# A change to a kernel

A Trainium2 kernel in Tile. Each change is traced through the code before it is run; then its result is given, and at the end why.

## The inputs

From the reference program:

~~~python
D_MODEL = 1024
BATCH = 1
SEQ = 256
DEPTH = 2
CHUNK = 64
Q_BLOCK = 128
SSD_HEADS = 8
SSD_HEAD_DIM = 64
SSD_WIDTH = SSD_HEADS * SSD_HEAD_DIM
SSD_GROUPS = 2
SSD_STATE = 128
SSD_CONV = 4
SSD_CHUNK = CHUNK
DIFF_HEADS = 4
DIFF_HEAD_DIM = 64
DIFF_V_DIM = 2 * DIFF_HEAD_DIM
DIFF_WIDTH = DIFF_HEADS * DIFF_V_DIM
ROT_DIM = DIFF_HEAD_DIM // 4
ROPE_THETA = 500000.0
MIX_WIDTH = SSD_WIDTH + DIFF_WIDTH
CONV_CH = SSD_WIDTH + 2 * SSD_GROUPS * SSD_STATE
QK_WIDTH = DIFF_HEADS * 2 * DIFF_HEAD_DIM
IN_SPLITS = (SSD_WIDTH, SSD_WIDTH + CONV_CH, SSD_WIDTH + CONV_CH + SSD_HEADS,
             SSD_WIDTH + CONV_CH + SSD_HEADS + QK_WIDTH,
             SSD_WIDTH + CONV_CH + SSD_HEADS + 2 * QK_WIDTH)
IN_COLS = SSD_WIDTH + CONV_CH + SSD_HEADS + 2 * QK_WIDTH + DIFF_WIDTH
D_FF = 2816
FFN_RES_WEIGHT = 0.5
DEEPNORM_ALPHA = (2 * DEPTH) ** 0.25
DEEPNORM_BETA = (8 * DEPTH) ** -0.25
N_SUB = 3
LN_EPS = 1e-5
~~~

The reference program's inputs, by name, type and shape:

~~~text
x: float32 [1, 256, 1024]
c: float32 [1, 1024]
positions: int32 [1, 256]
w_ada: float32 [2, 1024, 9216]
b_ada: float32 [2, 9216]
w_ffn_in: float32 [2, 2, 1024, 5632]
w_ffn_out: float32 [2, 2, 2816, 1024]
w_in: float32 [2, 1024, 3080]
conv_w: float32 [2, 4, 1024]
conv_b: float32 [2, 1024]
dt_bias: float32 [2, 8]
a_log: float32 [2, 8]
d_skip: float32 [2, 8]
ssd_norm_w: float32 [2, 512]
diff_lambda: float32 [2, 4, 64]
subln_w: float32 [2, 128]
w_out: float32 [2, 1024, 1024]
ln_g: float32 [2, 3, 1024]
ln_b: float32 [2, 3, 1024]
~~~

## The kernel

This version passes the check below. Parts that the changes do not touch are left out, as marked.

~~~python
import math
from contextlib import ExitStack
import numpy as np
import concourse.bass as bass
import concourse.tile as tile
from concourse import mybir
from concourse.masks import make_identity
from concourse._compat import with_exitstack
F32 = mybir.dt.float32
F32R = mybir.dt.float32r
I32 = mybir.dt.int32
AF = mybir.ActivationFunctionType
ALU = mybir.AluOpType
AX = mybir.AxisListType
PSUM = bass.MemoryType.PSUM
P = 128
D = 1024
KT = D // P
SEQ = 256
T = SEQ // P
DEPTH = 2
DFF = 2816
BC = 256
NB = DFF // BC
N_SUB = 3
ALPHA = (2 * DEPTH) ** 0.25
EPS = 1e-5
HEADS = 8
HD = 64
CHUNK = 64
ROPE_THETA = 500000.0
# ... lines 32 to 39 stand in the diff
    ctx: ExitStack,
    tc: tile.TileContext,
    x_in: bass.AP,
    c_in: bass.AP,
    positions: bass.AP,
    w_ada: bass.AP,
    b_ada: bass.AP,
    w_ffn_in: bass.AP,
# ... lines 48 to 61 left out
):
    nc = tc.nc
    V, S, G, PE = nc.vector, nc.scalar, nc.gpsimd, nc.tensor
    cp = ctx.enter_context(tc.tile_pool(name="cp", bufs=1))
    wp = ctx.enter_context(tc.tile_pool(name="wp", bufs=NW))
    rp = ctx.enter_context(tc.tile_pool(name="rp", bufs=NRAW))
    hp = ctx.enter_context(tc.tile_pool(name="hp", bufs=NDEF + LAG))
    tp = ctx.enter_context(tc.tile_pool(name="tp", bufs=2))
    sm = ctx.enter_context(tc.tile_pool(name="sm", bufs=3))
    pacc = ctx.enter_context(tc.tile_pool(name="pacc", bufs=2, space=PSUM))
    pgu = ctx.enter_context(tc.tile_pool(name="pgu", bufs=2, space=PSUM))
    pms = ctx.enter_context(tc.tile_pool(name="pms", bufs=2, space=PSUM))
    def wtile(shape, name, dt=F32):
        return wp.tile([P] + list(shape), dt, tag="w", name=name)
    def mps(name):
        return pms.tile([P, 512], F32, tag="ms", name=name)
    def gps(name):
        return pgu.tile([P, 512], F32, tag="gu", name=name)
    def aps(name):
        return pacc.tile([P, D], F32, tag="acc", name=name)
    def f(ap):
        return ap.bitcast(F32)
    def mm3(o, lh, ll, rh, rl, first, last):
        PE.matmul(o, lhsT=lh, rhs=rh, start=first, stop=False)
        PE.matmul(o, lhsT=lh, rhs=rl, start=False, stop=False)
        PE.matmul(o, lhsT=ll, rhs=rh, start=False, stop=last)
    def split(src, hi, lo):
        S.copy(hi, src)
        V.tensor_tensor(lo, src, f(hi), op=ALU.subtract)
    ident = cp.tile([P, P], F32, name="ident")
    make_identity(nc, ident)
    ones = cp.tile([P, P], F32, name="ones")
    G.memset(ones, 1.0)
    tri = cp.tile([P, P], F32, name="tri")
    G.affine_select(out=tri, in_=ones, compare_op=ALU.is_ge, fill=0.0, base=0,
                    pattern=[[1, P]], channel_multiplier=-1)
    gtm = cp.tile([P, P], F32, name="gtm")
    G.affine_select(out=gtm, in_=ones, compare_op=ALU.is_gt, fill=0.0, base=0,
                    pattern=[[-1, P]], channel_multiplier=1)
    neghalf = cp.tile([P, 16], F32, name="neghalf")
    G.memset(neghalf, -0.5)
    xs = cp.tile([P, T, D], F32, name="xs")
    uH = cp.tile([P, T, KT, P], F32R, name="uH")
    uL = cp.tile([P, T, KT, P], F32R, name="uL")
    def rstd(ms, n, name):
        r = sm.tile([P, 16], F32, tag="rs", name=name)
        G.tensor_tensor(r[:, :n], ms, neghalf[:, :n], op=ALU.pow)
        return r
    items = []
    pos = {"load": 0, "hi": 0, "lo": 0}
    raws, tiles, done = {}, {}, {}
    late = []
    def plan(kind, key, src):
        done[kind, key] = 2 * len(items) + 2
        items.append((kind, key, src))
    def issue_loads(upto):
        while pos["load"] < min(upto, len(items)):
            kind, key, src = items[pos["load"]]
            shape = [P, KT, BC] if kind == "cols" else [P, 2, D]
            raw = rp.tile(shape, F32, tag="raw", name=f"raw_{key}")
# ... lines 122 to 127 stand in the diff
        return raws[i][:, 4 * h:4 * h + 4, :] if kind == "cols" else raws[i][:, h, :]
    def hi_step():
# ... lines 130 to 136 stand in the diff
        hi = wtile(shape, f"h{key}_{h}", F32R)
        lo = wtile(shape, f"l{key}_{h}", F32R)
        tiles.setdefault((kind, key), []).append((hi, lo))
        S.copy(hi, raw_half(n))
        pos["hi"] += 1
        return True
    def hi(n):
        for _ in range(n):
            if pos["hi"] >= 2 * len(items) or pos["hi"] >= 2 * pos["load"] or not hi_step():
                return
    def step(n=1):
        for _ in range(n):
            k = pos["lo"]
            if k >= 2 * len(items):
                return
# ... lines 152 to 160 stand in the diff
                ht, lt = tiles[kind, key][h]
                V.tensor_tensor(lt, raw_half(k), f(ht), op=ALU.subtract)
            pos["lo"] += 1
            if h == 1:
                issue_loads(i + 1 + NRAW)
    def upto(kind, key):
        step(done[kind, key] - pos["lo"])
    def take(kind, key):
        upto(kind, key)
        return tiles.pop((kind, key))
    def flush():
        while late:
            late.pop(0)()
    cT = cp.tile([P, KT], F32, name="cT")
    bcol = []
    def setup_cond():
        crow = tp.tile([KT, P], F32, tag="row8", name="crow", bufs=1)
        nc.sync.dma_start(crow, c_in.rearrange("o (k p) -> (o k) p", p=P))
        brs = []
        for l in range(DEPTH):
            br = tp.tile([72, P], F32, tag=f"brow{l}", name=f"br{l}", bufs=1)
            brs.append(br)
            nc.sync.dma_start(br, b_ada[l].rearrange("(r p) -> r p", p=P))
        for t in range(T):
            nc.sync.dma_start(xs[:, t, :], x_in[0, t * P:(t + 1) * P, :])
        issue_loads(NRAW)
        pc = mps("pc")
        PE.transpose(pc[:, :KT], crow, ident[:KT, :KT])
        S.activation(cT, pc[:, :KT], AF.Silu)
        for l in range(DEPTH):
            pb = mps(f"pb{l}")
            PE.transpose(pb[:, :72], brs[l], ident[:72, :72])
            bt = cp.tile([P, 72], F32, name=f"bcol{l}")
# ... lines 194 to 201 stand in the diff
        return [(l, 3 * s + 2, q) for q in range(4)]
    def ada_step(key, raw, k):
        l, ch, q = key
        kt = 2 * q + k
        s, w = divmod(ch, 3)
        if kt == 0:
            adas[l, ch] = wtile([D], f"ada{l}_{ch}")
            if w == 2:
                G.memset(adas[l, ch], 0.0)
                nc.sync.dma_start(adas[l, ch][0:1, :], b_ada[l, ch * D:(ch + 1) * D].unsqueeze(0))
        acc = adas[l, ch]
        if kt == 0 and w < 2:
            V.tensor_scalar(acc, raw, cT[:, 0:1], None, op0=ALU.mult)
        else:
# ... lines 216 to 221 stand in the diff
            gr = wtile([D], f"gate{l}_{s}")
            gates[l, s] = gr
            half = 1.0 if s == 1 else 0.5
            for h in range(2):
                pp = mps(f"pg{l}_{s}_{h}")
# ... lines 227 to 320 stand in the diff
                fn()
        return gap
    H1 = lambda: hi(1)
    H2 = lambda: hi(2)
    ST = lambda: step(1)
    def form_a(o, t, w):
        for kt in range(KT):
            wh, wl = w[kt // 4]
            mm3(o, uH[:, t, kt, :], uL[:, t, kt, :], wh[:, kt % 4, :], wl[:, kt % 4, :], kt == 0, kt == KT - 1)
    def form_b(o, w, j):
        sl = slice(j * P, (j + 1) * P)
        for kt in range(KT):
            wh, wl = w[kt // 4]
            mm3(o, wh[:, kt % 4, sl], wl[:, kt % 4, sl], uH[:, :, kt, :], uL[:, :, kt, :], kt == 0, kt == KT - 1)
    class Ffn:
        def __init__(self, l, s, ada):
# ... lines 337 to 341 left out
            self.ada = list(ada)
        def plan_in(self, b):
            plan("cols", f"g{self.nm}_{b}", self.win[:, b * BC:(b + 1) * BC])
            plan("cols", f"u{self.nm}_{b}", self.win[:, DFF + b * BC:DFF + (b + 1) * BC])
        def plan_out(self, b):
            plan("rows", f"o{self.nm}_{b}", self.wout[b * BC:(b + 1) * BC, :])
        def plan(self):
            for b in range(NA):
                self.plan_in(b)
        def plan_rest(self):
            n = NB - NA - 1
            for b in range(NA, NB):
                self.plan_in(b)
                if b == NA:
                    for k in range(NA):
                        self.plan_out(k)
                else:
                    self.plan_out(b - 1)
                i = b - NA
                m = len(self.ada)
                lo_, hi_ = m * min(i, n) // n, m * min(i + 1, n) // n
                for a in self.ada[lo_:hi_]:
                    plan_ada(*a)
                self.mark = getattr(self, "mark", {})
                self.mark[b] = 2 * len(items)
            self.plan_out(NB - 1)
        def weights(self, b):
            return take("cols", f"g{self.nm}_{b}"), take("cols", f"u{self.nm}_{b}")
# ... lines 370 to 372 left out
        def evac(self, o, name):
            sg = tp.tile([P, BC], F32, tag="sg", name="sg" + name)
            S.activation(sg, o[:, 0:BC], AF.Silu)
# ... lines 376 to 378 left out
        def mm_a(self, t, b):
            if b not in self.wa:
                self.wa[b] = self.weights(b)
            o = gps(f"oa{self.nm}_{t}{b}")
# ... lines 383 to 385 left out
        def evac_a(self, t, b):
            self.oa[t, b] = self.evac(self.oa[t, b], f"a{self.nm}_{t}{b}")
        def turn_a(self, t, b):
            hf = self.oa.pop((t, b))
# ... lines 390 to 392 left out
            pt = mps(f"ph{self.nm}_{t}{b}")
            for j in range(2):
                PE.transpose(pt[:, j * P:(j + 1) * P], hf[:, j * P:(j + 1) * P], ident)
            ptv = pt[:, 0:BC].rearrange("p (j c) -> p j c", j=2)
            split(ptv, hH[:, :, t * P:(t + 1) * P], hL[:, :, t * P:(t + 1) * P])
        def start(self):
            for b in range(NA):
# ... lines 400 to 406 stand in the diff
                self.wos[b] = take("rows", f"o{self.nm}_{b}")
# ... lines 408 to 414 stand in the diff
        def out_both(self, b, j):
            self.out_mm(0, b, j)
            if b < NB - NDEF:
                self.out_mm(1, b, j)
        def rest(self, nxt):
            w0 = self.mark[NA]
            seq = [(1, b) for b in range(NA)]
            ev = [(0, b) for b in range(1, NA)] + seq
            prev = (0, 0)
            for i, (t, b) in enumerate(seq):
                self.mm_a(t, b)
                self.turn_a(*prev)
                self.evac_a(*ev[i])
                prev = ev[i]
                step((w0 - pos["lo"]) * (i + 1) // (len(seq) + 1))
                flush()
            for e in ev[len(seq):]:
                self.turn_a(*prev)
                self.evac_a(*e)
# ... lines 434 to 436 left out
            upto("rows", f"o{self.nm}_{0}")
# ... lines 438 to 440 left out
            rows = None
            for b in range(NA, NB):
                step(self.mark[b] - pos["lo"])
                w = self.weights(b)
                self.htile(b)
                if b == NB - 1:
                    rows = ln_rows(self.l, self.s)
                    target = done["rows", f"o{self.nm}_{b}"] + (4 if nxt else 0)
                else:
                    target = self.mark[b + 1]
                for j in range(2):
                    step((target - pos["lo"] + 1 - j) // (2 - j))
                    o = gps(f"ob{self.nm}_{b}{j}")
                    form_b(o[:, 0:BC], w[0], j)
                    form_b(o[:, BC:2 * BC], w[1], j)
                    self.out_both(b - 1, j)
                    hf = self.evac(o, f"b{self.nm}_{b}{j}")
# ... lines 458 to 468 stand in the diff
                return
            finish(self.l, self.s, 0, self.accs[0], rows, gaps({0: [H2], 1: [H1], 2: [ST], 3: [ST], 4: [ST], 5: [ST]}))
            nxt.start()
            finish(self.l, self.s, 1, self.accs[1], rows, gaps(nxt.gap1()))
    inv2pi = 1.0 / (2.0 * math.pi)
    cs_t = cp.tile([P, T, 2, 8], F32, name="cs_t")
    lam_t = cp.tile([P, DEPTH], F32, name="lam_t")
    nega = cp.tile([P, DEPTH * HEADS], F32, name="nega")
    dtb = cp.tile([P, DEPTH * HEADS], F32, name="dtb")
    dsk = cp.tile([P, DEPTH * HEADS], F32, name="dsk")
    def setup_mixer():
        inv = np.float32(ROPE_THETA) ** (-np.arange(8, dtype=np.float32) * np.float32(2.0) / np.float32(16))
        posi = sm.tile([P, T], I32, tag="posi", name="posi", bufs=1)
        for t in range(T):
            nc.sync.dma_start(posi[:, t:t + 1], positions[0:1, t * P:(t + 1) * P].rearrange("o p -> p o"))
        posf = sm.tile([P, T], F32, tag="posf", name="posf", bufs=1)
        V.tensor_copy(posf, posi)
        ang = sm.tile([P, T, 8], F32, tag="ang", name="ang", bufs=1)
        for j in range(8):
            V.tensor_scalar(ang[:, :, j], posf, float(inv[j]), None, op0=ALU.mult)
        MAGIC = 12582912.0
        kk = sm.tile([P, T, 8], F32, tag="kk", name="kk", bufs=1)
        V.tensor_scalar(kk, ang, inv2pi, None, op0=ALU.mult)
        V.tensor_scalar(kk, kk, MAGIC, None, op0=ALU.add)
        V.tensor_scalar(kk, kk, MAGIC, None, op0=ALU.subtract)
        c1 = 6.28125
        c2 = float(np.float32(np.float32((2 * math.pi - c1) * 2 ** 20).astype(np.int32)) / 2 ** 20)
        c3 = 2 * math.pi - c1 - c2
        for cc in (c1, c2, c3):
            V.scalar_tensor_tensor(ang, kk, -cc, ang, op0=ALU.mult, op1=ALU.add)
        V.tensor_scalar(ang, ang, 3.1415925, -3.1415925, op0=ALU.min, op1=ALU.max)
        S.activation(cs_t[:, :, 1, :], ang, AF.Sin)
        sh = sm.tile([P, T, 8], F32, tag="sh", name="sh", bufs=1)
        S.activation(sh, ang, AF.Sin, scale=0.5)
        V.tensor_tensor(sh, sh, sh, op=ALU.mult)
        V.tensor_scalar(cs_t[:, :, 0, :], sh, -2.0, 1.0, op0=ALU.mult, op1=ALU.add)
        nc.sync.dma_start(nega, a_log.rearrange("l h -> (l h)").partition_broadcast(P))
        nc.sync.dma_start(dtb, dt_bias.rearrange("l h -> (l h)").partition_broadcast(P))
        nc.sync.dma_start(dsk, d_skip.rearrange("l h -> (l h)").partition_broadcast(P))
        lt = wtile([DEPTH * 2, 2, 64], "dl")
        nc.sync.dma_start(lt.rearrange("p a b d -> p (a b d)"),
                          diff_lambda.rearrange("l r d -> (l r d)").partition_broadcast(P))
        S.activation(nega, nega, AF.Exp)
        V.tensor_scalar(nega, nega, -1.0, None, op0=ALU.mult)
        V.tensor_scalar(dsk, dsk, 0.5, None, op0=ALU.mult)
        V.tensor_tensor(lt[:, :, 0, :], lt[:, :, 0, :], lt[:, :, 1, :], op=ALU.mult)
        le = sm.tile([P, DEPTH * 2], F32, tag="le", name="le", bufs=1)
        V.tensor_reduce(le, lt[:, :, 0, :], axis=AX.X, op=ALU.add)
        S.activation(le, le, AF.Exp)
        for l in range(DEPTH):
            li = 0.8 - 0.6 * math.exp(-0.3 * l)
            V.tensor_tensor(lam_t[:, l:l + 1], le[:, 2 * l + 1:2 * l + 2], le[:, 2 * l:2 * l + 1], op=ALU.subtract)
# ... lines 521 to 527 stand in the diff
            self.qk = None
        def plan_cols(self, key, c0):
            plan("cols", key + self.nm, self.win[:, c0:c0 + BC])
        def plan(self):
# ... lines 532 to 543 stand in the diff
                plan("rows", f"w{q}{self.nm}", self.wo2d[q * 256:(q + 1) * 256, :])
        def proj(self, i, t):
            o = gps(f"oqk{self.nm}_{t}{i}")
            for j in range(2):
                k = 2 * i + j
                if k not in self.w:
                    self.w[k] = take("cols", f"qk{k}{self.nm}")
                form_a(o[:, j * BC:(j + 1) * BC], t, self.w[k])
            self.o[i, t] = o
        def evac(self, i, t):
            S.copy(self.qk[i][:, t, :], self.o.pop((i, t)))
        def start(self):
            self.qk = [wtile([T, 512], f"qk{self.nm}_{i}") for i in range(2)]
            for i in range(2):
                self.proj(i, 0)
        def gap1(self):
            return {1: [H1], 2: [lambda: self.evac(0, 0)], 3: [ST], 4: [ST]}
        def rest(self, nxt):
            mixer(self, nxt)
    def mixer(mx_, nxt):
        l, qk, nm = mx_.l, mx_.qk, mx_.nm
# ... lines 565 to 567 left out
        cvr = tp.tile([40, P], F32, tag="cvr", name="cvr" + nm, bufs=1)
        nc.sync.dma_start(cvr[0:32, :], conv_w[l].rearrange("i (c p) -> (i c) p", p=P))
        nc.sync.dma_start(cvr[32:40, :], conv_b[l].rearrange("(c p) -> c p", p=P))
        wdt = sm.tile([P, KT, HEADS], F32, tag="wdt", name="wdt" + nm, bufs=1)
        nc.sync.dma_start(wdt, win[:, DT0:DT0 + HEADS].rearrange("(k p) c -> p k c", p=P))
        snw = tp.tile([P, 512], F32, tag="snw", name="snw" + nm, bufs=1)
        nc.sync.dma_start(snw, ssd_norm_w[l].partition_broadcast(P))
        sbw = tp.tile([P, P], F32, tag="sbw", name="sbw" + nm, bufs=1)
        nc.sync.dma_start(sbw, subln_w[l].partition_broadcast(P))
        qkT = [wtile([4, SEQ], f"qkT{nm}_{i}") for i in range(2)]
        qT, kT = qkT
        def rope(i, t):
            qv = qk[i][:, t, :].rearrange("p (m d) -> p m d", m=8)
            tr = sm.tile([P, 4, 8, 8], F32, tag="rope", name=f"rope{nm}_{i}{t}", bufs=1)
            co = cs_t[:, t, 0, :].unsqueeze(1).broadcast_to([P, 8, 8])
            si = cs_t[:, t, 1, :].unsqueeze(1).broadcast_to([P, 8, 8])
# ... lines 584 to 589 left out
            V.tensor_tensor(t2, tr[:, 2], tr[:, 3], op=ALU.add)
        def turn_qk(i, t):
            pt = mps(f"pqk{nm}_{i}{t}")
            for p_ in range(4):
                PE.transpose(pt[:, p_ * P:(p_ + 1) * P], qk[i][:, t, p_ * P:(p_ + 1) * P], ident)
            S.copy(qkT[i][:, :, t * P:(t + 1) * P], pt.rearrange("p (a b) -> p a b", a=4))
        xcx = wtile([4, SEQ], "xcx" + nm)
        xcb = wtile([4, SEQ], "xcb" + nm)
        cv = sm.tile([P, 5, 8], F32, tag="cv", name="cv" + nm, bufs=1)
        xo = {}
        def xbc_mm(b):
            w = take("cols", f"c{b}{nm}")
            o = gps(f"oc{nm}_{b}")
# ... lines 603 to 627 left out
        def sx(name):
            return sm.tile(bcs, F32, tag="sx", name=name + nm, bufs=6)
# ... lines 630 to 673 left out
        at = {}
        def scores_mm(t):
            nk = (t + 1) * P
            if t == 0:
                sc = aps(f"sc{nm}_0").rearrange("p (j h k) -> p j h k", j=2, h=4)
                scv = [sc[:, 0], sc[:, 1]]
            else:
                scv = [aps(f"sc{nm}_1{j}").rearrange("p (h k) -> p h k", h=4) for j in range(2)]
            at[t] = scv
            for j in range(2):
                for h in range(4):
                    PE.matmul(scv[j][:, h, :], lhsT=qT[64 * j:64 * j + 64, h, t * P:(t + 1) * P],
                              rhs=kT[64 * j:64 * j + 64, h, 0:nk], start=True, stop=True)
        def softmax(t):
            nk = (t + 1) * P
            scv = at[t]
            pr = [wtile([4, nk], f"pr{nm}_{t}{j}") for j in range(2)]
            mx = sm.tile([P, 8], F32, tag="mx", name=f"mx{nm}_{t}", bufs=2)
            ssum = sm.tile([P, 8], F32, tag="ss", name=f"ss{nm}_{t}", bufs=2)
            for j in range(2):
                V.memset(scv[j][0:CHUNK, :, nk - CHUNK:nk], -1e30)
                V.tensor_reduce(mx[:, 4 * j:4 * j + 4], scv[j], axis=AX.X, op=ALU.max)
                V.tensor_scalar(mx[:, 4 * j:4 * j + 4], mx[:, 4 * j:4 * j + 4], -0.125, None, op0=ALU.mult)
                for h in range(4):
                    S.activation(pr[j][:, h, :], scv[j][:, h, :], AF.Exp, bias=mx[:, 4 * j + h:4 * j + h + 1],
                                 scale=0.125, accum_out=ssum[:, 4 * j + h:4 * j + h + 1])
            at[t] = pr, ssum
# ... lines 701 to 709 left out
        def turn_a(t):
            aT = wtile([T, 4, P], f"aT{nm}_{t}")
            for kt in range(t + 1):
                pt = mps(f"paT{nm}_{t}{kt}")
# ... lines 714 to 717 left out
        def av(t, vt):
# ... lines 719 to 724 left out
            sq = wtile([512], f"sqo{nm}_{t}")
# ... lines 726 to 745 left out
        def gram():
            g_ = wtile([2, 3, P], "gm" + nm)
            for g in range(2):
                Bt, Ct = xcb[:, g, :], xcb[:, 2 + g, :]
                pg = mps(f"pgm{nm}_{g}")
# ... lines 751 to 758 left out
        def turn_x(t):
            pt = mps(f"pxs{nm}_{t}")
# ... lines 761 to 770 left out
        def seg(t):
            am = ssd[t]
            mt = wtile([HEADS, P], f"mt{nm}_{t}")
            for g in range(2):
# ... lines 775 to 777 left out
                S.activation(mt[:, 4 * g:4 * g + 4, :], ps.rearrange("p (h k) -> p h k", h=4), AF.Exp)
            ssd[t] = mt
        def seg_mul(t):
            mt = ssd[t]
            for g in range(2):
                mg = mt[:, 4 * g:4 * g + 4, :]
                V.tensor_tensor(mg, mg, gm[:, g, t, :].unsqueeze(1).broadcast_to([P, 4, P]), op=ALU.mult)
        def carry():
            xe = wtile([512], "xe" + nm)
            V.tensor_tensor(h3(xe), h3(xd[:, 0, :]), hbc(ecs[:, 0:8]), op=ALU.mult)
            pf = mps("pf" + nm)
            for g in range(2):
                PE.matmul(pf[:, g * 256:(g + 1) * 256], lhsT=gm[:, g, 2, :], rhs=xe[:, g * 256:(g + 1) * 256],
                          start=True, stop=True)
            yo = wtile([512], "yo" + nm)
            V.tensor_tensor(h3(yo), h3(pf), hbc(ecs[:, 8:16]), op=ALU.mult)
            V.tensor_tensor(xk[:, 1, :], xk[:, 1, :], yo, op=ALU.add)
        yvt = []
        def y_mm(t):
            mt = ssd.pop(t)
            pd = mps(f"pd{nm}_{t}")
            for h in range(HEADS):
                PE.matmul(pd[:, h * HD:(h + 1) * HD], lhsT=mt[:, h, :], rhs=xd[:, t, h * HD:(h + 1) * HD],
                          start=True, stop=True)
            if not yvt:
                yvt.append(wtile([T, 512], "yv" + nm))
            V.tensor_tensor(yvt[0][:, t, :], pd, xk[:, t, :], op=ALU.add)
        def gate_z(t):
            o = zv.pop(("z", t))
            yv = yvt[0][:, t, :]
            zt = wtile([512], f"zt{nm}_{t}")
            S.activation(zt, o, AF.Tanh, scale=0.5)
            V.scalar_tensor_tensor(zt, zt, 1.0, o, op0=ALU.add, op1=ALU.mult)
            V.tensor_tensor(yv, yv, zt, op=ALU.mult)
            sy = sm.tile([P, 2], F32, tag="sy", name=f"sy{nm}_{t}")
            for g in range(2):
                gs = slice(g * 256, (g + 1) * 256)
                S.activation(zt[:, gs], yv[:, gs], AF.Square, accum_out=sy[:, g:g + 1])
            V.tensor_scalar(sy, sy, 0.25 / 256.0, EPS, op0=ALU.mult, op1=ALU.add)
            r = rstd(sy, 2, f"ry{nm}_{t}")
            y = yc(t, 0)
            for g in range(2):
                gs = slice(g * 256, (g + 1) * 256)
                V.scalar_tensor_tensor(y[:, gs], yv[:, gs], r[:, g:g + 1], snw[:, gs], op0=ALU.mult, op1=ALU.mult)
        def to_feature(t, half):
            y = yc(t, half)
            pt = mps(f"py{nm}_{t}{half}")
            for k in range(4):
                PE.transpose(pt[:, k * P:(k + 1) * P], y[:, k * P:(k + 1) * P], ident)
            split(pt.rearrange("p (k c) -> p k c", k=4), uH[:, t, 4 * half:4 * half + 4, :],
                  uL[:, t, 4 * half:4 * half + 4, :])
        wo = {}
        accs = {}
        def proj(t, half):
            if t not in accs:
                accs[t] = aps(f"acc{nm}_{t}")
            for k in range(4 * half, 4 * half + 4):
                if k // 2 not in wo:
                    wo[k // 2] = take("rows", f"w{k // 2}{nm}")
                wh, wl = wo[k // 2][k % 2]
                for h in range(2):
# ... lines 839 to 844 stand in the diff
        V.tensor_copy(cv.rearrange("p a b -> p (a b)"), pcv[:, :40])
        V.tensor_scalar(snw, snw, 0.5, None, op0=ALU.mult)
        V.tensor_scalar(sbw, sbw, 1.0 - lam_init, None, op0=ALU.mult)
        split(wdt, wdh, wdl)
# ... lines 849 to 862 stand in the diff
        xbc_mm(2)
# ... lines 864 to 887 stand in the diff
        tok_mm("v", 0)
        vt = wtile([T, 512], "vt" + nm)
        seg_pre(1)
        seg_mul(0)
        combine(1)
# ... lines 893 to 916 stand in the diff
        gate_z(1)
        proj(0, 1)
        to_feature(0, 0)
        rows = ln_rows(l, s)
        proj(0, 0)
        to_feature(1, 0)
        proj(1, 1)
        proj(1, 0)
        step(4)
# ... lines 926 to 957 stand in the diff
def kernel(**inputs):
    import numpy as _np
    import concourse.bacc as _bacc
    import concourse.tile as _tile
    from concourse import mybir as _mybir
    from concourse.bass_utils import run_bass_kernel_spmd as _run
    nc = _bacc.Bacc("TRN2", target_bir_lowering=False, num_devices=1)
    arrays, args = {}, []
    for name in _INS:
        a = _np.ascontiguousarray(inputs[name])
        arrays[f"in_{name}_dram"] = a
        args.append(nc.dram_tensor(f"in_{name}_dram", a.shape, _mybir.dt.from_np(a.dtype), kind="ExternalInput").ap())
    for i, (shape, dtype) in enumerate(_OUTS):
        dt = _mybir.dt.from_np(_np.dtype(dtype))
        args.append(nc.dram_tensor(f"out_{i}_dram", shape, dt, kind="ExternalOutput").ap())
# ... lines 973 to 977 left out
~~~

## The check

Each version is built for the chip and then run in the instruction-level simulator with its race detector on. The run must end, and the outputs must be finite and agree with the reference within bounds. A version can fail by a data race, a semaphore race, a deadlock, NaN or inf, wrong values, a read of memory that it has not written, or a refusal by the build. The simulator fills memory that was never written with NaN and refuses most reads of bytes that still belong to an earlier tile. Tile gives a tile its slot at its first write; tiles of one tag take their slots in the order in which the code first writes them, while other ready work may be reordered; a deadlock over slots is found when the kernel is built.

## Change 1, to the kernel above

~~~diff
--- before.py
+++ after.py
@@ -32,8 +32,8 @@
 Z0, X0, DT0, Q0, K0, V0 = 0, 512, 1536, 1544, 2056, 2568
 NA = 2
 NDEF = 3
-NW = 31
-NRAW = 3
+NW = 26
+NRAW = 4
 LAG = 1
 @with_exitstack
 def kernel_body(
@@ -122,6 +122,13 @@
             nc.sync.dma_start(raw, src.rearrange("(k p) c -> p k c", p=P))
             raws[pos["load"]] = raw
             pos["load"] += 1
+    sel = []
+    for h in range(2):
+        sl = cp.tile([P, P], F32, name=f"sel{h}")
+        G.memset(sl, 0.0)
+        G.memset(sl[32 * h:32 * h + 2, :], 1.0)
+        G.memset(sl[64 + 32 * h:65 + 32 * h, :], 1.0)
+        sel.append(sl)
     def raw_half(n):
         i, h = divmod(n, 2)
         kind = items[i][0]
@@ -130,7 +137,7 @@
         n = pos["hi"]
         i, h = divmod(n, 2)
         kind, key, _ = items[i]
-        if kind == "ada":
+        if kind in ("ada", "adp"):
             return False
         issue_loads(i + 1)
         shape = [4, BC] if kind == "cols" else [D]
@@ -152,9 +159,9 @@
             i, h = divmod(k, 2)
             kind, key, _ = items[i]
             issue_loads(i + 1)
-            if kind == "ada":
+            if kind in ("ada", "adp"):
                 pos["hi"] = max(pos["hi"], k + 1)
-                ada_step(key, raw_half(k), h)
+                (ada_step if kind == "ada" else adp_step)(key, raw_half(k), h)
             else:
                 if pos["hi"] <= k:
                     hi_step()
@@ -194,8 +201,8 @@
             V.tensor_copy(bt, pb[:, :72])
             bcol.append(bt)
     mods, gates, adas = {}, {}, {}
-    def plan_ada(l, ch, q):
-        plan("ada", (l, ch, q), w_ada[l, q * 256:(q + 1) * 256, ch * D:(ch + 1) * D])
+    def plan_ada(l, ch, q, pe=False):
+        plan("adp" if pe else "ada", (l, ch, q), w_ada[l, q * 256:(q + 1) * 256, ch * D:(ch + 1) * D])
     def plan_mod(l, s):
         return [(l, 3 * s + w, q) for w in range(2) for q in range(4)]
     def plan_gate(l, s):
@@ -216,6 +223,58 @@
             V.scalar_tensor_tensor(acc, raw, cT[:, kt:kt + 1], acc, op0=ALU.mult, op1=ALU.add)
         if kt == KT - 1:
             late.append(lambda: ada_post(l, s, w, adas.pop((l, ch))))
+    adp = {"free": None}
+    def adp_step(key, raw, k):
+        l, ch, q = key
+        kt = 2 * q + k
+        s, w = divmod(ch, 3)
+        if kt == 0:
+            if (l, s) == (0, 0):
+                adp[l, ch] = gps(f"adp{l}_{ch}")
+            elif adp["free"] is None:
+                two = aps(f"adp{l}_{ch}")
+                adp[l, ch], adp["free"] = two[:, 0:512], two[:, 512:1024]
+            else:
+                adp[l, ch], adp["free"] = adp["free"], None
+            V.memset(adp[l, ch], 0.0)
+        pa = adp[l, ch]
+        for h in range(2):
+            j = 32 * (2 * k + h)
+            PE.matmul(pa[j:j + 1, :], lhsT=cT[:, kt:kt + 1], rhs=raw[:, h * 512:(h + 1) * 512],
+                      start=(q == 0), stop=(q == 3), tile_position=(0, j))
+        if kt == KT - 1:
+            late.append(lambda: adp_post(l, s, w, adp.pop((l, ch))))
+    def adp_post(l, s, w, pa):
+        ch = 3 * s + w
+        cpy = wtile([512], f"adc{l}_{ch}")
+        S.copy(cpy, pa)
+        if w == 2:
+            gr = wtile([D], f"gate{l}_{s}")
+            gates[l, s] = gr
+            half = 1.0 if s == 1 else 0.5
+            for h in range(2):
+                c0 = ch * D + h * 512
+                nc.sync.dma_start(cpy[32 * h + 1:32 * h + 2, :], b_ada[l, c0:c0 + 512].unsqueeze(0))
+            for h in range(2):
+                pp = mps(f"pg{l}_{s}_{h}")
+                PE.matmul(pp, lhsT=sel[h], rhs=cpy, start=True, stop=True)
+                V.tensor_scalar(gr[:, h * 512:(h + 1) * 512], pp, 1.0, half, op0=ALU.add, op1=ALU.mult)
+            return
+        pp = mps(f"pm{l}_{ch}")
+        for k in range(KT):
+            PE.matmul(pp[:, k:k + 1], lhsT=cpy[:, (k % 4) * P:(k % 4 + 1) * P], rhs=sel[k // 4][:, 0:1],
+                      start=True, stop=True)
+        mod_cols(l, s, w, pp)
+    def mod_cols(l, s, w, pp):
+        ch = 3 * s + w
+        if w == 0:
+            mods[l, s] = sm.tile([P, 2, KT], F32, tag="mod", name=f"mod{l}_{s}", bufs=3)
+        md = mods[l, s]
+        bc = bcol[l][:, ch * KT:(ch + 1) * KT]
+        if w == 0:
+            V.tensor_tensor(md[:, 0, :], pp[:, :KT], bc, op=ALU.add)
+        else:
+            V.scalar_tensor_tensor(md[:, 1, :], pp[:, :KT], 1.0, bc, op0=ALU.add, op1=ALU.add)
     def ada_post(l, s, w, acc):
         ch = 3 * s + w
         if w == 2:
@@ -227,94 +286,109 @@
                 PE.matmul(pp, lhsT=ones, rhs=acc[:, h * 512:(h + 1) * 512], start=True, stop=True)
                 V.tensor_scalar(gr[:, h * 512:(h + 1) * 512], pp, 1.0, half, op0=ALU.add, op1=ALU.mult)
             return
-        if w == 0:
-            mods[l, s] = sm.tile([P, 2, KT], F32, tag="mod", name=f"mod{l}_{s}", bufs=3)
-        md = mods[l, s]
         pp = mps(f"pm{l}_{ch}")
         for k in range(KT):
             PE.matmul(pp[:, k:k + 1], lhsT=acc[:, k * P:(k + 1) * P], rhs=ones[:, 0:1], start=True, stop=True)
-        bc = bcol[l][:, ch * KT:(ch + 1) * KT]
-        if w == 0:
-            V.tensor_tensor(md[:, 0, :], pp[:, :KT], bc, op=ALU.add)
-        else:
-            V.scalar_tensor_tensor(md[:, 1, :], pp[:, :KT], 1.0, bc, op0=ALU.add, op1=ALU.add)
+        mod_cols(l, s, w, pp)
+    HALF = (slice(0, 512), slice(512, 1024))
+    def add2(a2, name):
+        nm_ = sm.tile([P, 1], F32, tag="nm", name="nm" + name)
+        V.tensor_scalar(nm_, a2[:, 0:1], a2[:, 1:2], -1.0 / D, op0=ALU.add, op1=ALU.mult)
+        return nm_
+    def sum_sq(src, nmean, junk, name):
+        ss = sm.tile([P, 2], F32, tag="css", name="ss" + name)
+        for h in range(2):
+            S.activation(junk[:, HALF[h]], src[:, HALF[h]], AF.Square, bias=nmean, accum_out=ss[:, h:h + 1])
+        return ss
     def rstd_of(ss, name):
-        ve = sm.tile([P, 1], F32, tag="ve", name="ve" + name)
-        V.tensor_scalar(ve, ss, 1.0 / D, EPS, op0=ALU.mult, op1=ALU.add)
-        return rstd(ve, 1, "r" + name)
-    def neg_mean(sm_, name):
-        nm_ = sm.tile([P, 1], F32, tag="nm", name="nm" + name)
-        V.tensor_scalar(nm_, sm_, -1.0 / D, None, op0=ALU.mult)
-        return nm_
-    def centred_sq(src, nmean, junk, name):
-        ss = sm.tile([P, 1], F32, tag="css", name="ss" + name)
-        S.activation(junk, src, AF.Square, bias=nmean, accum_out=ss)
-        return ss
-    def modulate(l, s, t, nmean, junk, gap):
-        md = mods[l, s]
+        ve = sm.tile([P, 2], F32, tag="ve", name="ve" + name)
+        V.tensor_scalar(ve[:, 0:1], ss[:, 0:1], ss[:, 1:2], 1.0 / D, op0=ALU.add, op1=ALU.mult)
+        V.tensor_scalar(ve[:, 1:2], ve[:, 0:1], EPS, None, op0=ALU.add)
+        return rstd(ve[:, 1:2], 1, "r" + name)
+    def standardise(l, s, t, nmean, ss, gap, turn):
         nm = f"m{l}_{s}_{t}"
-        ss = centred_sq(xs[:, t, :], nmean, junk, nm)
-        gap(2)
         r = rstd_of(ss, nm)
         gap(3)
         xn = wtile([D], "xn" + nm)
         pts = []
         for h in range(2):
-            hs = slice(512 * h, 512 * (h + 1))
-            V.tensor_scalar(xn[:, hs], xs[:, t, hs], nmean[:, 0:1], r[:, 0:1], op0=ALU.add, op1=ALU.mult)
-            pt = mps(f"pt{nm}_{h}")
+            V.tensor_scalar(xn[:, HALF[h]], xs[:, t, HALF[h]], nmean[:, 0:1], r[:, 0:1], op0=ALU.add, op1=ALU.mult)
+            pt = turn(h)
             pts.append(pt)
             for k in range(4):
                 kk = 4 * h + k
                 PE.transpose(pt[:, k * P:(k + 1) * P], xn[:, kk * P:(kk + 1) * P], ident)
         gap(4)
+        return pts
+    def modulate(l, s, t, pts, gap):
+        md = mods[l, s]
+        nm = f"m{l}_{s}_{t}"
         for h in range(2):
             u = tp.tile([P, 4, P], F32, tag="u", name=f"u{nm}_{h}")
             for k in range(4):
                 kk = 4 * h + k
-                S.activation(u[:, k, :], pts[h][:, k * P:(k + 1) * P], AF.Identity,
-                             bias=md[:, 0, kk:kk + 1], scale=md[:, 1, kk:kk + 1])
+                src = pts[h][:, k * P:(k + 1) * P]
+                if k < 2:
+                    S.activation(u[:, k, :], src, AF.Identity, bias=md[:, 0, kk:kk + 1], scale=md[:, 1, kk:kk + 1])
+                else:
+                    V.tensor_scalar(u[:, k, :], src, md[:, 1, kk:kk + 1], md[:, 0, kk:kk + 1],
+                                    op0=ALU.mult, op1=ALU.add)
             split(u, uH[:, t, 4 * h:4 * h + 4, :], uL[:, t, 4 * h:4 * h + 4, :])
             gap(5 + h)
-    def modulate_first(t, gap):
+    def first_stats(t):
         nm = f"i{t}"
-        s1 = sm.tile([P, 1], F32, tag="s1", name="s1" + nm)
-        V.tensor_reduce(s1, xs[:, t, :], axis=AX.X, op=ALU.add)
-        nmean = neg_mean(s1, nm)
-        modulate(0, 0, t, nmean, aps("jk" + nm), gap)
+        s1 = sm.tile([P, 2], F32, tag="s1", name="s1" + nm)
+        for h in range(2):
+            V.tensor_reduce(s1[:, h:h + 1], xs[:, t, HALF[h]], axis=AX.X, op=ALU.add)
+        nmean = add2(s1, nm)
+        two = aps("pt" + nm)
+        ss = sum_sq(xs[:, t, :], nmean, two, nm)
+        return standardise(0, 0, t, nmean, ss, gaps({}), lambda h: two[:, HALF[h]])
     def ln_rows(l, s):
         lg = wtile([D], f"lg{l}_{s}")
         nc.sync.dma_start(lg, ln_g[l, s].partition_broadcast(P))
         lb = wtile([D], f"lb{l}_{s}")
         nc.sync.dma_start(lb, ln_b[l, s].partition_broadcast(P))
-        return lg, lb
+        slb = sm.tile([P, 1], F32, tag="slb", name=f"slb{l}_{s}", bufs=2)
+        S.activation(lb, lb, AF.Identity, accum_out=slb)
+        return lg, lb, slb
     def next_sub(l, s):
         if s < N_SUB - 1:
             return l, s + 1
         return (l + 1, 0) if l < DEPTH - 1 else None
     def finish(l, s, t, acc, rows, gap):
-        lg, lb = rows
+        lg, lb, slb = rows
         nm = f"p{l}_{s}_{t}"
         fg = wtile([D], "fg" + nm)
         gap(0)
-        V.tensor_tensor(fg, acc, gates[l, s], op=ALU.mult)
-        s1 = sm.tile([P, 1], F32, tag="s1", name="s1" + nm)
-        V.scalar_tensor_tensor(fg, xs[:, t, :], ALPHA, fg, op0=ALU.mult, op1=ALU.add, accum_out=s1)
-        nmean = neg_mean(s1, nm)
-        ss = centred_sq(fg, nmean, acc, nm)
-        V.scalar_tensor_tensor(fg, fg, nmean[:, 0:1], lg, op0=ALU.add, op1=ALU.mult)
+        s1 = sm.tile([P, 2], F32, tag="s1", name="s1" + nm)
+        for h in range(2):
+            hs = HALF[h]
+            V.tensor_tensor(fg[:, hs], acc[:, hs], gates[l, s][:, hs], op=ALU.mult)
+            V.scalar_tensor_tensor(fg[:, hs], xs[:, t, hs], ALPHA, fg[:, hs], op0=ALU.mult, op1=ALU.add,
+                                   accum_out=s1[:, h:h + 1])
+        nmean = add2(s1, nm)
+        ss = sum_sq(fg, nmean, acc, nm)
+        sq = sm.tile([P, 1], F32, tag="sq1", name="sq" + nm)
+        V.scalar_tensor_tensor(fg, fg, nmean[:, 0:1], lg, op0=ALU.add, op1=ALU.mult, accum_out=sq)
         r = rstd_of(ss, nm)
         gap(1)
         nx = next_sub(l, s)
         if nx is None:
-            for h in range(2):
-                hs = slice(512 * h, 512 * (h + 1))
+            for hs in HALF:
                 V.scalar_tensor_tensor(xs[:, t, hs], fg[:, hs], r[:, 0:1], lb[:, hs], op0=ALU.mult, op1=ALU.add)
                 nc.sync.dma_start(out[0, t * P:(t + 1) * P, hs], xs[:, t, hs])
             return
-        s2 = sm.tile([P, 1], F32, tag="s2", name="s2" + nm)
-        V.scalar_tensor_tensor(xs[:, t, :], fg, r[:, 0:1], lb, op0=ALU.mult, op1=ALU.add, accum_out=s2)
-        modulate(nx[0], nx[1], t, neg_mean(s2, "q" + nm), acc, gap)
+        n2 = sm.tile([P, 2], F32, tag="n2", name="n2" + nm)
+        V.tensor_scalar(n2[:, 0:1], sq, r[:, 0:1], slb[:, 0:1], op0=ALU.mult, op1=ALU.add)
+        V.tensor_scalar(n2[:, 1:2], n2[:, 0:1], -1.0 / D, None, op0=ALU.mult)
+        for hs in HALF:
+            V.scalar_tensor_tensor(xs[:, t, hs], fg[:, hs], r[:, 0:1], lb[:, hs], op0=ALU.mult, op1=ALU.add)
+        nmean = n2[:, 1:2]
+        ss = sum_sq(xs[:, t, :], nmean, acc, "q" + nm)
+        gap(2)
+        pts = standardise(nx[0], nx[1], t, nmean, ss, gap, lambda h: mps(f"pt{nm}_{h}"))
+        modulate(nx[0], nx[1], t, pts, gap)
     def gaps(table):
         def gap(i):
             for fn in table.get(i, ()):
@@ -400,7 +474,7 @@
                 self.mm_a(0, b)
         def gap1(self):
             return {1: [H1], 2: [lambda: self.evac_a(0, 0)], 3: [ST], 4: [ST]}
-        def out_mm(self, t, b, j):
+        def out_mm(self, t, b, j, halves=(0, 1)):
             if self.accs[t] is None:
                 self.accs[t] = aps(f"acc{self.nm}_{t}")
             if b not in self.wos:
@@ -408,7 +482,7 @@
             hH, hL = self.hts[b]
             wh, wl = self.wos[b][j]
             tk = slice(t * P, (t + 1) * P)
-            for h in range(2):
+            for h in halves:
                 cs = slice(h * 512, (h + 1) * 512)
                 mm3(self.accs[t][:, cs], hH[:, j, tk], hL[:, j, tk], wh[:, cs], wl[:, cs],
                     b == 0 and j == 0, b == NB - 1 and j == 1)
@@ -458,11 +532,13 @@
                     hH, hL = self.hts[b]
                     split(hf, hH[:, j, :], hL[:, j, :])
                     flush()
-            for j in range(2):
-                self.out_mm(0, NB - 1, j)
-            for b in range(NB - NDEF, NB):
+            for h in range(2):
                 for j in range(2):
-                    self.out_mm(1, b, j)
+                    self.out_mm(0, NB - 1, j, (h,))
+            for h in range(2):
+                for b in range(NB - NDEF, NB):
+                    for j in range(2):
+                        self.out_mm(1, b, j, (h,))
             if nxt is None:
                 for t in range(T):
                     finish(self.l, self.s, t, self.accs[t], rows, gaps({}))
@@ -521,7 +597,7 @@
             V.tensor_scalar(lam_t[:, l:l + 1], lam_t[:, l:l + 1], li, None, op0=ALU.subtract)
     class Mixer:
         def __init__(self, l, ada):
-            self.l, self.ada = l, list(ada)
+            self.l, self.ada = l, ada
             self.win, self.wo2d = w_in[l], w_out[l]
             self.nm = f"x{l}"
             self.w, self.o = {}, {}
@@ -532,12 +608,15 @@
             for i, c0 in enumerate((Q0, Q0 + BC, K0, K0 + BC)):
                 self.plan_cols(f"qk{i}", c0)
         def plan_rest(self):
-            for b in (2, 3, 0, 1):
+            early, ada = self.ada
+            for n, b in enumerate((2, 3, 0, 1)):
                 self.plan_cols(f"c{b}", X0 + b * BC)
+                for a in early[2 * n:2 * n + 2]:
+                    plan_ada(*a, pe=True)
             for i in range(2):
                 self.plan_cols(f"v{i}", V0 + i * BC)
-            for a in self.ada:
-                plan_ada(*a)
+            for a in ada:
+                plan_ada(*a, pe=True)
             for i in range(2):
                 self.plan_cols(f"z{i}", Z0 + i * BC)
             for q in (2, 3, 0, 1):
@@ -839,6 +918,8 @@
                     cs = slice(h * 512, (h + 1) * 512)
                     mm3(accs[t][:, cs], uH[:, t, k, :], uL[:, t, k, :], wh[:, cs], wl[:, cs],
                         half == 1 and k == 4, half == 0 and k == 3)
+        def cols(n):
+            upto("cols", n + nm)
         mx_.proj(0, 1)
         pcv = mps("pcv" + nm)
         PE.transpose(pcv[:, :40], cvr, ident[:40, :40])
@@ -849,14 +930,14 @@
         rope(0, 0)
         mx_.evac(1, 0)
         turn_qk(0, 0)
-        step(2)
+        cols("c2")
         rope(1, 0)
         mx_.proj(1, 1)
         mx_.w = {}
         turn_qk(1, 0)
         mx_.evac(0, 1)
         rope(0, 1)
-        step(2)
+        cols("c3")
         dtp = dt_mm()
         mx_.evac(1, 1)
         rope(1, 1)
@@ -864,24 +945,25 @@
         turn_qk(0, 1)
         turn_qk(1, 1)
         dt_finish(*dtp)
-        step(2)
+        cols("c0")
         xbc_evac(2)
         scores_mm(0)
         xbc_mm(3)
         softmax(0)
-        step(2)
+        cols("c1")
         xbc_evac(3)
-        scores_mm(1)
         xbc_mm(0)
         cums()
-        softmax(1)
-        step(2)
+        cols("v0")
+        flush()
         xbc_evac(0)
+        scores_mm(1)
         gm = gram()
         xbc_mm(1)
+        softmax(1)
         seg_pre(0)
         combine(0)
-        step(2)
+        cols("v1")
         xbc_evac(1)
         turn_a(0)
         seg(0)
@@ -893,24 +975,23 @@
         S.copy(vt[:, 0, :], zv.pop(("v", 0)))
         turn_x(0)
         turn_x(1)
-        step(2)
         seg(1)
         y_mm(0)
         tok_mm("v", 1)
+        cols("z0")
         seg_mul(1)
         turn_a(1)
         S.copy(vt[:, 1, :], zv.pop(("v", 1)))
         av(0, vt)
         carry()
-        step(2)
+        cols("z1")
         y_mm(1)
-        upto("cols", f"z0{nm}")
         tok_mm("z", 0)
         flush()
         av(1, vt)
         gate_z(0)
         to_feature(0, 1)
-        step(2)
+        upto("rows", f"w2{nm}")
         tok_mm("z", 1)
         to_feature(1, 1)
         upto("rows", f"w3{nm}")
@@ -926,32 +1007,29 @@
         finish(l, s, 0, accs[0], rows, gaps({0: [H2], 1: [H1], 2: [ST], 3: [ST], 4: [ST], 5: [ST]}))
         nxt.start()
         finish(l, s, 1, accs[1], rows, gaps(nxt.gap1()))
-    if True:
-        subs = []
-        for l in range(DEPTH):
-            m = [plan_mod(l, s) for s in range(N_SUB)]
-            g = [plan_gate(l, s) for s in range(N_SUB)]
-            if l + 1 < DEPTH:
-                after = plan_mod(l + 1, 0) + plan_gate(l + 1, 0)
-            else:
-                after = []
-            first = m[1] + g[0] + m[2] if l == 0 else m[1] + m[2]
-            subs += [Ffn(l, 0, first), Mixer(l, g[1]), Ffn(l, 2, g[2] + after)]
-        for a in plan_mod(0, 0):
-            plan_ada(*a)
-        n0 = 2 * len(items)
-        for sub in subs:
-            sub.plan()
-            sub.plan_rest()
-        setup_cond()
-        step(n0)
-        flush()
-        setup_mixer()
-        modulate_first(0, gaps({3: [H1]}))
-        subs[0].start()
-        modulate_first(1, gaps(subs[0].gap1()))
-        for i, sub in enumerate(subs):
-            sub.rest(subs[i + 1] if i + 1 < len(subs) else None)
+    subs = []
+    for l in range(DEPTH):
+        m = [plan_mod(l, s) for s in range(N_SUB)]
+        g = [plan_gate(l, s) for s in range(N_SUB)]
+        after = plan_mod(l + 1, 0) if l + 1 < DEPTH else []
+        subs += [Ffn(l, 0, m[1] + g[0]), Mixer(l, (m[2], g[1])), Ffn(l, 2, g[2] + after)]
+    for a in plan_mod(0, 0):
+        plan_ada(*a, pe=True)
+    n0 = 2 * len(items)
+    for sub in subs:
+        sub.plan()
+        sub.plan_rest()
+    setup_cond()
+    pts = [first_stats(t) for t in range(T)]
+    step(n0)
+    flush()
+    setup_mixer()
+    hi(2)
+    modulate(0, 0, 0, pts[0], gaps({}))
+    subs[0].start()
+    modulate(0, 0, 1, pts[1], gaps({5: [lambda: subs[0].evac_a(0, 0)]}))
+    for i, sub in enumerate(subs):
+        sub.rest(subs[i + 1] if i + 1 < len(subs) else None)
 _INS = ['x', 'c', 'positions', 'w_ada', 'b_ada', 'w_ffn_in', 'w_ffn_out', 'w_in', 'conv_w', 'conv_b',
         'dt_bias', 'a_log', 'd_skip', 'ssd_norm_w', 'diff_lambda', 'subln_w', 'w_out', 'ln_g', 'ln_b']
 _OUTS = [((1, 256, 1024), 'float32')]
~~~

### Trace

1. The hunks, in order.
- `NW` 31 to 26 (tag "w"), `NRAW` 3 to 4 (tag "raw").
- New `sel[0]`, `sel[1]` in `cp`, written by GpSimd memsets.
- `hi_step` and `step` gain the kind "adp"; `plan_ada` gains `pe`.
- New `adp_step` (PSUM tags "gu", "acc"; one-partition matmuls with `tile_position=(0, j)`), `adp_post` (tags "w", "ms"), `mod_cols`.
- Statistics per half: `add2`, `sum_sq`, `rstd_of`; `standardise`, `modulate` (Scalar and Vector), `first_stats`, `slb`, `finish`.
- `out_mm` gains `halves`; the FFN tail is reordered.
- Mixer: `ada` becomes `(early, ada)`, `cols()` replaces `step(2)`, `scores_mm(1)` and `softmax(1)` move.
- Top level: new `subs` lists, `first_stats` before `step(n0)`.

2. Which ada chunks are planned? With `g[s] = plan_gate(l, s)` giving chunk 3s+2:
- Old code, layer 0: `m[1] + g[0] + m[2]`, then `g[1]`, then `g[2] + after`, where `after` held `plan_mod(1,0) + plan_gate(1,0)`.
- New code, every layer: `m[1] + g[0]`, then `(m[2], g[1])`, then `g[2] + after`, where `after` is `plan_mod(l+1, 0)` only.
- `g[0]` of layer 1 is now planned in `Ffn(1, 0)`, so every gate and mod is still planned once.
- `plan_rest` spreads 12 items over n = 8 trips (b = 2..9). Trip b = 9 has lo 10, hi 12; `step(self.mark[9] - ...)` runs the last, and the `flush()` after `split` posts it before `finish`.
- For layer 0, `g[2] + after` is also 12 items; mod (1,0) is posted at b = 9, ahead of `modulate`. Coverage holds.

3. The `sel` memsets. For h = 0: rows 0:2 and 64:65. For h = 1: rows 32:34 and 96:97. All starts are multiples of 32. The zeroing and the ones touch the same tile, so Tile orders them.

4. `adp_step` arithmetic. kt = 2q + k; `raw_half` gives `raws[i][:, h, :]`, rows q·256 + k·128 + p, matching `cT[:, kt]`.
- j = 32(2k + h): (k0,h0) 0, (k0,h1) 32, (k1,h0) 64, (k1,h1) 96.
- Each of the four groups has `start=(q == 0)` and `stop=(q == 3)`.
- Does a later start wipe an earlier group? The Trainium skill (PSUM — Partial Sum Buffer) states that a first matmul clears the bits of its bank only in the quadrants it writes, and that groups in different quadrants are independent. Each j owns a quadrant, so the four sums survive.
- The output starts at partition j and the column tile is j, so the tile position agrees with the operand.
- `V.memset(adp[l, ch], 0.0)` covers all 128 partitions, so `S.copy(cpy, pa)` reads zeros elsewhere, not NaN.

5. `adp_post`. For w < 2, column k uses `cpy[:, (k%4)*P:...]` against `sel[k//4][:, 0:1]`. For k = 0..3 this adds rows 0, 1, 64; row 1 is zero, and rows 0 and 64 are the two k-parities of half 0. For k = 7 it adds rows 32, 33, 96 at columns 384..511, feature 896 + p. For w = 2 the bias is written by DMA to rows 1 and 33 after the copy, and `lhsT=sel[h]` adds it once to every partition. The values match `ada_post`.

6. PSUM slots at start-up.
- "acc" (2 slots): both `first_stats` tiles, held until `modulate(0,0,t)`.
- Chunks (0,0) and (0,1) take the two "gu" slots and are released by `S.copy` in `flush()`, before `mm_a(0,0)` and `mm_a(0,1)`.
- `evac_a(0,0)` at gap 5 frees one "gu" slot for `mm_a(1,0)`.
- `two` is junk for `sum_sq`, then overwritten whole by eight transposes. No cycle forms.

7. "acc" slots in the mixer. Plan order: c2, ch6 q0 q1, c3, ch6 q2 q3, c0, ch7 q0 q1, c1, ch7 q2 q3, v0, v1, ch5 q0..3, z0.
- `cols("c3")` first writes tile A (`two`); the previous `accs[0]`, `accs[1]` were read by `finish` earlier in code.
- `cols("c1")` gives ch7 A's second half and sets "free" to None. `scores_mm(0)` takes slot two, and `softmax(0)` ends it.
- `cols("v0")` ends ch7; `flush()` copies both halves and A is released. Only then does `scores_mm(1)` take two slots, which is the reason for its move.
- `cols("z0")` runs ch5: tile B is taken after `softmax(1)`, and `adp["free"]` becomes B[:, 512:1024]. The `flush()` after `tok_mm("z", 0)` posts only ch5.

8. The leftover half. After the mixer of layer 0, `adp["free"]` still holds B's second half; nothing resets it. The FFN items use `plan_ada(*a)` without `pe`, so the next "adp" item is (1, 6, 0) in the mixer of layer 1. There `adp["free"] is None` is false, and `adp[l, ch], adp["free"] = adp["free"], None` makes `V.memset` and the matmuls write B again.
- A tile is released after all its accessors, so B now keeps one "acc" slot from layer 0's mixer to layer 1's mixer.
- In between, `proj(0,1)` writes `accs[0]` into the other slot, and `proj(1,1)` first writes `accs[1]`, which needs a slot while B and `accs[0]` are live.
- `accs[0]` is last touched in `finish(l, s, 0, ...)` by `sum_sq(xs..., acc, "q"...)` on Scalar, later in code. Can it run first? It needs `proj(0,0)`, "w" slots and `ln_rows`, not `accs[1]`, so other ready work may move ahead and this place may resolve.

9. The same shortage in `Ffn(0, 2)`. One free slot serves `accs[0]` and `accs[1]`.
- `out_both(0, 0)` writes `accs[0]`, then `out_mm(1, 0, 0)` first writes `accs[1]`, which waits for the release of `accs[0]`, that is, after `out_mm(0, 10, ·)` and `finish`.
- `hp` has `NDEF + LAG` = 4 slots. `hts[b]` is read by `out_mm(1, b, j)`, so `hts[0..3]` cannot be released until `accs[1]` exists. A fifth hidden tile of that tag cannot be written, yet `accs[0]` needs `hts[4..10]` to finish. The lines of `htile` are left out.
- The printed "w" pool gives the same cycle without them: each `wos[b]` is four tiles read by `out_mm(1, b, ·)`; b = 0..7 hold 32 tiles against 26 slots.
- B cannot yield either: its later writes need (1, 6, 0), whose raw slot follows the loads of this FFN, whose splits need "w" slots. The cycle is closed on every schedule.

10. Remaining places.
- `n2` forms -(r·sq + slb)/D, the negated mean of the new `xs`; `slb` comes from an in-place Identity with `accum_out`.
- `rstd_of` and `add2` use an fp32 pointer scalar and a constant; the Vector branch of `modulate` has one PSUM tensor input and two fp32 pointer scalars.
- The reordered tails keep `b == 0 and j == 0` as start and (10, 1) as stop per half.
- SBUF: "w" drops 5 × 4 KiB, raw adds 8 KiB, `sel` adds 1 KiB, so the total shrinks by 11 KiB.
- Whether 26 "w" slots suffice elsewhere depends on lines left out; a shortage there would also be a deadlock.

11. Weighing. Steps 3 to 7 and 10 show no wrong value, unwritten read or illegal operand. Steps 8 and 9 show B pinned across a whole layer, leaving one "acc" slot for two interleaved accumulators, with a cycle through the "w" tiles. This holds on every schedule and is found at build time, before any simulation. The forecast is a deadlock over slots.

Verdict before the run: it deadlocks (chance of passing: 6 in 100).

### Result

The version deadlocked.

~~~text
DeadlockException: Deadlock detected!
Tile accx0_1_3822 (needed by I-3823, InstMatmult from kernel.py::85) is waiting for a slot of tag 'acc' of pool 'pacc' (bufs=2); all of that tag's slots are held by accx0_0_3733, adp0_5_3444.
Tile lu02_0_1_3886 (needed by I-3888, InstTensorTensor from kernel.py::169) is waiting for a slot of tag 'w' of pool 'wp' (bufs=26); all of that tag's slots are held by gate0_1_3594, hg02_0_0_3871, hg02_0_1_3875, hu02_0_0_3881, hu02_0_1_3885, hw0x0_0_3771, hw0x0_1_3775, hw1x0_0_3793, hw1x0_1_3797, hw2x0_0_3645, hw2x0_1_3649, hw3x0_0_3711, hw3x0_1_3715, lb0_1_3767, lg02_0_0_3872, lg02_0_1_3876, lg0_1_3765, lu02_0_0_3882, lw0x0_0_3772, lw0x0_1_3776, lw1x0_0_3794, lw1x0_1_3798, lw2x0_0_3646, lw2x0_1_3650, lw3x0_0_3712, lw3x0_1_3716.
Tile raw_u02_2_3889 (needed by I-3890, InstDMACopy from kernel.py::122) is waiting for a slot of tag 'raw' of pool 'rp' (bufs=4); all of that tag's slots are held by raw_g02_1_3779, raw_g02_2_3879, raw_u02_0_3719, raw_u02_1_3801.
If the tiles on a line above must be live at the same time, raise bufs= for their tag or give some of them another tag.
  line 1051, in kernel: with _tile.TileContext(nc) as tc:
~~~

## Trying a fix

Step 8 found this fault. `adp0_5_3444` is its tile B, kept by the leftover `adp["free"]`; with `accx0_0_3733` it holds both "acc" slots, so `accx0_1_3822` waits already in the mixer, before step 9's place. The full "w" and "raw" tags are named beside it.

~~~diff
--- before.py
+++ after.py
@@ -234,5 +234,5 @@
             elif adp["free"] is None:
                 two = aps(f"adp{l}_{ch}")
-                adp[l, ch], adp["free"] = two[:, 0:512], two[:, 512:1024]
+                adp[l, ch], adp["free"] = two[:, 0:512], two[:, 512:1024] if w < 2 else None
             else:
                 adp[l, ch], adp["free"] = adp["free"], None
~~~

Chunk 5 has w = 2, so its tile leaves no spare half and is released after the copy in `flush()`, before `proj(0, 1)`. Chunks 6 and 7 still share a tile, and chunk 6 of layer 1 takes a fresh one. Once `accx0_1` is written, the sixteen "w" tiles of `wo` can go. A shortage of "w" later, with 26 slots, or a wrong value that the build never reached, remains the main risk. Chance of passing: 84 in 100.

The patched version passed the check.

The run confirms that releasing `adp0_5` lets the build finish and that 26 "w" slots then suffice; the patched version was not run on a chip. The patch cures the fault. It gives up reusing the gate chunk's spare half, while chunks 6 and 7 still share a tile; clearing `adp["free"]` at the head of `mixer` is another place, not run.

## Why change 1 failed

Tile releases a tile only after its last accessor, and tiles of one tag are first written in code order; both rules are Tile's. They close the cycle in layer 0's mixer.

- The 16 `wo` tiles are read by `proj(1, ·)` and stay live.
- The gate, `lg` and `lb` add 3.
- `step(4)` asks for 8 more: 16 + 3 + 8 = 27 against `NW = 26`.

The 27th comes before `fg` of `finish`, so `accs[0]` cannot be released and `accs[1]` gets no slot. The "raw" wait follows, since those raws await their splits.

Before the change no ada chunk took an "acc" slot: `ada_step` summed in "w" tiles, and the two accumulators had both slots.

With `None` for w = 2, `S.copy(cpy, pa)` is the gate tile's last accessor.

On a chip. The build stops while the instructions are being ordered, so no program exists and nothing reaches a chip.

The trace in hindsight. Step 8 decided it: the leftover `adp["free"]` pins B across a layer. The cycle was placed too late.

Step 8 is false at "not `accs[1]`, so other ready work may move ahead". `fg` needs a "w" slot behind `step(4)`, and sixteen of the tiles ahead of it are freed only by `proj(1, ·)`, which needs `accs[1]`. The build stops there.

Step 9's cycle in `Ffn(0, 2)` is not in the message and was not run. It would come from the same pinned tile, which the patched version releases. Its `hp` argument rested on the left-out `htile`.

Step 2 is off by one trip of `rest` at "`step(self.mark[9] - ...)` runs the last" and at "posted at b = 9": in trip b = 8, `target = self.mark[b + 1]` already steps to `mark[9]` at j = 1, and that trip's `flush()` posts the last chunk; coverage still holds.

The patched version settles step 10's doubt: 26 "w" slots suffice once B is released.

To carry over. When a change hands out halves of one pooled PSUM tile through state that persists across calls, count the takers in each call: where a call ends with a half left over, the tile lives on until the taker in a later call has used that half, even if the total over all calls is even, as it is here. Then count the slots of every tag held behind the first tile that has to wait, in first-write order, before assuming the wait resolves.
